# A change to a kernel

A Trainium2 kernel in raw Bass. Each change is traced through the code before it is run; then its result is given, and at the end why.

## The inputs

From the reference program:

~~~python
D_MODEL = 1024
BATCH = 1
SEQ = 128
DEPTH = 2
DEC_BATCH = 1
DEC_SEQ = 512
PAST_LEN = 128
GRID_W = 64
ROPE_THETA = 10000.0
NORM_EPS = 1e-6
Q_BLOCK = 128
NEG_INF = -1e30
DIFF_HEADS = 4
DIFF_QK_DIM = 64
DIFF_V_DIM = 2 * DIFF_QK_DIM
MLA_HEADS = 8
MLA_Q_RANK = 384
MLA_KV_RANK = 256
MLA_NOPE_DIM = 64
MLA_ROPE_DIM = 32
MLA_V_DIM = 64
AB_IN_SIZES = (DIFF_HEADS * 2 * DIFF_QK_DIM, DIFF_HEADS * 2 * DIFF_QK_DIM, DIFF_HEADS * DIFF_V_DIM,
               MLA_Q_RANK, MLA_KV_RANK, MLA_ROPE_DIM)
AB_IN = sum(AB_IN_SIZES)
AB_OUT = DIFF_HEADS * DIFF_V_DIM + MLA_HEADS * MLA_V_DIM
SWA_HEADS = 16
SWA_KV_HEADS = 4
SWA_GROUP = SWA_HEADS // SWA_KV_HEADS
SWA_HEAD_DIM = 64
WINDOW = 128
SWA_OUT = SWA_HEADS * SWA_HEAD_DIM
SWA_IN = SWA_OUT + 2 * SWA_KV_HEADS * SWA_HEAD_DIM
N_EXPERTS = 16
N_GROUPS = 4
EXPERTS_PER_GROUP = N_EXPERTS // N_GROUPS
TOP_K = 2
D_EXPERT = 256
N_AB_LAYERS = (DEPTH + 1) // 2
N_SWA_LAYERS = DEPTH // 2
F32 = jnp.float32
~~~

The reference program's inputs, by name, type and shape:

~~~text
x_prompt: float32 [1, 128, 1024]
x_sample: float32 [1, 512, 1024]
cache_diff_k: float32 [1, 1, 128, 4, 2, 64]
cache_diff_v: float32 [1, 1, 128, 4, 128]
cache_mla_ckv: float32 [1, 1, 128, 256]
cache_mla_krope: float32 [1, 1, 128, 32]
cache_swa_k: float32 [1, 1, 128, 4, 64]
cache_swa_v: float32 [1, 1, 128, 4, 64]
c: float32 [1, 1024]
c_ctx: float32 [1024]
ada_w: float32 [2, 1024, 6144]
ada_b: float32 [2, 6144]
norm1_g: float32 [2, 1024]
norm2_g: float32 [2, 1024]
final_norm_g: float32 [1024]
ab_w_in: float32 [1, 1024, 2208]
diff_lambda: float32 [1, 4, 64]
diff_subln_g: float32 [1, 128]
mla_q_norm_g: float32 [1, 384]
mla_w_qb: float32 [1, 384, 768]
mla_kv_norm_g: float32 [1, 256]
mla_w_kvb: float32 [1, 256, 1024]
ab_w_out: float32 [1, 1024, 1024]
swa_w_in: float32 [1, 1024, 1536]
swa_sink: float32 [1, 16]
swa_w_out: float32 [1, 1024, 1024]
router_w: float32 [1024, 16]
router_bias: float32 [16]
moe_w_gate: float32 [2, 16, 1024, 256]
moe_w_up: float32 [2, 16, 1024, 256]
moe_w_down: float32 [2, 16, 256, 1024]
~~~

## The kernel

This version passes the check below. Parts that the changes do not touch are left out, as marked.

~~~python
import math
from contextlib import ExitStack
import numpy as np
import concourse.bass as bass
from concourse import mybir
F32 = mybir.dt.float32
I32 = mybir.dt.int32
ALU = mybir.AluOpType
ACT = mybir.ActivationFunctionType
AX_X = mybir.AxisListType.X
P = 128
D = 1024
KC = D // P
MT = 5
# ... lines 15 to 17 left out
NKEY = KT * P
AB_IN = 2208
QL, CKV, KR = 384, 256, 32
# ... lines 21 to 27 stand in the diff
SWA_IN = 1536
KB = 256
(C_ID, C_TRI, C_ONE, C_M1, C_M2, C_C64, C_S64, C_C32, C_S32, C_THR, C_IOTA, C_LE, C_CODE, C_TOK, C_SCL,
 NCONST) = np.cumsum([0, P, P, P, P, P, 256, 256, P, P, 80, NT * E, E * E, 4, MT, 1]).tolist()
def constants():
# ... lines 33 to 36 left out
    c[:, C_ONE:C_ONE + P] = 1.0
# ... lines 38 to 51 left out
    c[:, C_THR:C_THR + 80] = np.tile(np.arange(MT) * P, E)
    c[:, C_IOTA:C_IOTA + NT * E] = np.repeat(np.arange(NT), E)
    c[:, C_LE:C_LE + E * E] = (np.arange(E)[None, :] <= np.arange(E)[:, None]).reshape(-1)
# ... lines 55 to 81 left out
def build(nc, x_prompt, x_sample, cache_diff_k, cache_diff_v, cache_mla_ckv, cache_mla_krope, cache_swa_k,
          cache_swa_v, c_s, c_ctx, ada_w, ada_b, norm1_g, norm2_g, final_norm_g, ab_w_in, diff_lambda,
          diff_subln_g, mla_q_norm_g, mla_w_qb, mla_kv_norm_g, mla_w_kvb, ab_w_out, swa_w_in, swa_sink,
          swa_w_out, router_w, router_bias, moe_w_gate, moe_w_up, moe_w_down, consts,
          y_prompt, y_sample, new_diff_k, new_diff_v, new_mla_ckv, new_mla_krope, new_swa_k, new_swa_v):
    with ExitStack() as ctx:
# ... lines 88 to 100 left out
        ps = ctx.enter_context(nc.psum_tensor("ps", [P, 8, 512], F32))
        X = sb("x_rows", [P, MT * D])
        H = sb("region_h", [P, 20 * KB])
        A = sb("region_a", [P, 80 * KB])
        B = sb("region_b", [P, 48 * KB])
        ST = sb("region_st", [P, 12 * KB])
        G = sb("region_g", [P, 8 * KB])
        cst = sb("cst", [P, NCONST])
        def view(region, at, *dims):
            v = region[:, at:at + int(np.prod(dims))]
            names = "abcd"[:len(dims)]
            if len(dims) > 1:
                v = v.rearrange(f"p ({' '.join(names)}) -> p {' '.join(names)}", **dict(zip(names[1:], dims[1:])))
            return v
        ident = cst[:, C_ID:C_ID + P]
        tri = cst[:, C_TRI:C_TRI + P]
        ones = cst[:, C_ONE:C_ONE + P]
# ... lines 118 to 120 left out
        hT = view(H, 0, KC, MT * P)
        w_in = view(A, 0, KC, AB_IN)
        qaT = view(A, KC * AB_IN, 4, MT * P)
        qbT = view(A, 0, MH, MT * P)
        kbT = view(A, 20 * KB, MH, NKEY)
# ... lines 126 to 132 stand in the diff
        krT = view(B, 17 * KB + 1920, NKEY)
        ckvT = view(B, 17 * KB + 1920 + 768, 2, NKEY)
        kaT = view(B, 34 * KB, 4, NKEY)
        w_abo = view(B, 0, KC, D)
        qsT = view(B, 0, 8, MT * P)
        ksT = view(B, 20 * KB, 4, NKEY)
        vs = view(B, 32 * KB, KT, 256)
        wg = [view(B, s * 24 * KB, KC, F) for s in range(2)]
        wu = [view(B, s * 24 * KB + 8 * KB, KC, F) for s in range(2)]
        wd = [view(B, s * 24 * KB + 16 * KB, 2, D) for s in range(2)]
        yc = [view(B, i * 4 * KB, D) for i in range(2 * MT)]
        radd = [view(ST, i * P, P) for i in range(2)]
# ... lines 145 to 151 stand in the diff
        rtmp = view(ST, 4 * KB, 512)
        rtmp2 = view(ST, 6 * KB, 512)
        qlrow = view(ST, 8 * KB, QL)
        cvrow = view(ST, 8 * KB + QL, CKV + KR)
        qbrow = [view(ST, 0, 768), view(ST, 8 * KB, 768)]
        qsrow = view(ST, 0, D)
        ksrow = view(ST, 8 * KB, 4, 2, 64)
        prow = [view(ST, i * 644, 644) for i in range(2)]
        pT = [view(ST, 1288 + i * 640, MT, P) for i in range(2)]
        xn = [view(G, i * D, D) for i in range(2)]
        gate = xn
        bc = [view(A, at * KB, 4, D) for at in (56, 0)]
        xg = [[view(A, at * KB + i * D, D) for i in range(2)] for at in (72, 16)]
        xgT = [[view(A, at * KB + i * D, KC, P) for i in range(2)] for at in (48, 24)]
        yr = [view(H, i * D, D) for i in range(2)]
        aT = [view(H, 8 * KB + i * 2 * P, 2 * P) for i in range(2)]
        ebuf = [view(H, 10 * KB + i * 2 * P, 2 * P) for i in range(2)]
        rt = [12 * KB]
        def route_tmp(*dims):
            at = rt[0]
            rt[0] += int(np.prod(dims))
            assert rt[0] <= 20 * KB
# ... lines 174 to 178 left out
        tot, cum, pref, slot = (route_tmp(MT, E) for _ in range(4))
        cnt, ntile, ends, starts = (route_tmp(E) for _ in range(4))
        thr_hit = route_tmp(E, MT)
        le_hit = route_tmp(E, E)
        cache_k = sb("cache_k_rows", [P, 512])
        cache_c = view(ST, 8 * KB + QL + CKV + KR, CKV + KR)
# ... lines 185 to 187 left out
        cin = sb("cond_in", [P, 2, KC])
        cex = sb("cond_exp", [P, 2, KC])
        csil = sb("cond_silu", [P, 2, KC])
        gcols = sb("gain_cols", [P, 4])
        rw = sb("router_w_sb", [P, KC, E])
        rbias = sb("router_bias_sb", [P, E])
# ... lines 194 to 206 left out
        scores = sb("scores", [P, MT, E])
        wsel = sb("wsel", [P, 4, MT])
        slots = sb("slots", [P, 2, MT], I32)
        eidf = sb("eid_f", [P, NT])
        eidi = sb("eid_i", [P, NT], I32)
        idrow = sb("slot_rows", [P, P])
        idall = sb("slot_ids", [P, NT], I32)
        idt = [sb(f"slot_ids_now{i}", [P, 1], I32) for i in range(2)]
        ada_rows = scratch("ada_rows", [2, 2, 6 * D])
        h2_dram = scratch("h2_rows", [MT * P, D])
        slot_dram = scratch("slot_tokens", [NT * P, 1])
        y_dram = scratch("expert_rows", [NT * P, D])
        ld_cst, ld_c, ld_x, ld_x2, ld_small, ld_mod = (sem(n) for n in ("ld_cst", "ld_c", "ld_x", "ld_x2", "ld_small", "ld_mod"))
        ld_ada = [sem(f"ld_ada{i}") for i in range(3)]
# ... lines 221 to 270 left out
        ld_wswa, ld_scache, zeroed, ld_fg = (sem(n) for n in ("ld_wswa", "ld_scache", "zeroed", "ld_fg"))
        s_filled = sem("s_filled")
        s_adaev, s_adatr = sem("s_adaev"), sem("s_adatr")
        s_cexp, s_csil, s_adamm, s_adac, s_adat, s_adar, s_adast, s_adat2, s_adacol = (
            sem(n) for n in ("s_cexp", "s_csil", "s_adamm", "s_adac", "s_adat", "s_adar", "s_adast", "s_adat2", "s_adacol"))
# ... lines 276 to 284 left out
        s_mt, s_gu, s_dn, s_xea, s_xed, s_ex, s_mc, s_act, s_yea, s_yed, s_idc, s_comb = (
# ... lines 286 to 290 left out
        s_yw = [[sem(f"s_yw{b}_l{l}") for b in range(2)] for l in range(2)]
        s_yc = [Repeated(f"s_yc{m}", 32) for m in range(MT)]
        s_fss, s_fvar, s_fr, s_fy, s_fout = (sem(n) for n in ("s_fss", "s_fvar", "s_fr", "s_fy", "s_fout"))
# ... lines 294 to 299 stand in the diff
        def cond(m):
            return 1 if m == PROMPT else 0
# ... lines 302 to 328 left out
        ada_src = ada_w.rearrange("l (p k) n -> l p k n", k=KC)
        kp = "(k p) n -> p k n"
        block = ctx.enter_context(nc.Block())
        @block.sync
        def _(sp):
            sp.dma_start(cst[:], consts).then_inc(ld_cst, 16)
            sp.dma_start(cin[:, 0, :], c_s.rearrange("a (p k) -> p (a k)", k=KC)).then_inc(ld_c, 16)
# ... lines 336 to 357 stand in the diff
                    sp.dma_start(wkvb[:, k, t * 512:(t + 1) * 512].rearrange("p (h d) -> p h d", d=64),
                                 mla_w_kvb[0, k * P:(k + 1) * P, :].rearrange("p (h t d) -> p h t d", t=2, d=64)[:, :, t, :])\
# ... lines 360 to 368 stand in the diff
            load_rows(gate, 0, 2, ld_gate.sem)
            sp.wait_ge(s_abrow, MT)
# ... lines 371 to 378 left out
            sp.dma_start(w_abo, ab_w_out[0].rearrange(kp, p=P)).then_inc(ld_wout.sem, 16)
# ... lines 380 to 383 left out
            for l in range(2):
                if l == 0:
                    for w, j in enumerate((4, 3)):
# ... lines 387 to 393 stand in the diff
                    for t in range(2):
                        sp.dma_start(cache_k.rearrange("p (h t d) -> p h t d", t=2, d=64)[:, :, t, :],
# ... lines 396 to 401 stand in the diff
                    sp.dma_start(new_swa_v.rearrange("a b s h d -> s (a b h d)"), vs[:, PROMPT_KT, :]).then_inc(s_swout, 16)
                    sp.wait_ge(s_swp, 3 * MT)
                    for w, j in enumerate((4, 3)):
                        load_rows([bc[1][:, 2 * w, :], bc[1][:, 2 * w + 1, :]], 1, j, ld_bc.sem)
                    sp.wait_ge(s_swout, 32)
                for m in range(MT):
# ... lines 408 to 413 stand in the diff
                    return sp.value_load(eidi[0:1, bass.ds(t, 1)], min_val=0, max_val=E - 1)
                def weights(e, b, down):
                    todo = ((wd[b], moe_w_down),) if down else ((wg[b], moe_w_gate), (wu[b], moe_w_up))
                    for dst, src in todo:
                        sp.dma_start(dst, src[l][bass.ds(e, 1), :, :].rearrange("e (k p) n -> p (e k) n", p=P))\
                            .then_inc((s_wd if down else s_wgu)[l][b], 16)
                def expert_rows_out(i, b):
                    t = 2 * i + b
                    sp.wait_ge(s_yea[l], t + 3)
                    sp.wait_ge(s_yed[l], t + 3)
                    sp.dma_start(y_dram[bass.ds(t * P, P), :], yr[b]).then_inc(s_yw[l][b], 16)
                sp.wait_ge(s_ids.sem, s_ids.at(l, 1))
                for b in range(2):
# ... lines 427 to 442 stand in the diff
            sp.dma_start(bc[1][:, 0, :], row_bc(final_norm_g.rearrange("(a d) -> a d", a=1))).then_inc(ld_fg, 16)
            for m in range(MT):
# ... lines 445 to 450 left out
        def _(act):
            for q in range(4):
                act.dma_start(w_in[:, 2 * q:2 * q + 2, :], ab_w_in[0].rearrange(kp, p=P)[:, 2 * q:2 * q + 2, :])\
# ... lines 454 to 484 left out
            def ada_rows_out(l):
                for i in range(12 * l, 12 * l + 12):
# ... lines 487 to 497 stand in the diff
                kt = PROMPT_KT if m == PROMPT else m
                nc.scalar.activation(kaT[:, :, kt * P:(kt + 1) * P], ps[:, 1, :].rearrange("p (c t) -> p c t", c=4),
                                     ACT.Copy).then_inc(s_abta, 1)
                act.wait_ge(s_abt, 4 * m + 3)
                for k in range(3):
                    ins = nc.scalar.activation(qlT[:, k, m * P:(m + 1) * P], ps[:, 2, k * P:(k + 1) * P], ACT.Copy,
                                               scale=gcols[:, k:k + 1])
                ins.then_inc(s_abta, 1)
            for m in range(MT):
# ... lines 507 to 520 left out
                nc.scalar.activation(qlrow, ps[:, 4 + n % 4, 0:QL], ACT.Copy, scale=rstd[:, 8:9]).then_inc(s_aba, 1)
                nc.scalar.activation(cvrow[:, 0:CKV], ps[:, 4 + (n + 1) % 4, 0:CKV], ACT.Copy, scale=rstd[:, 9:10])
                nc.scalar.activation(cvrow[:, CKV:], ps[:, 4 + (n + 1) % 4, CKV:CKV + KR], ACT.Copy).then_inc(s_aba, 1)
                act.wait_ge(s_abp, n + 5)
                kt = PROMPT_KT if m == PROMPT else m
                nc.scalar.activation(vd[:, kt, :], ps[:, 4 + (n + 4) % 4, :], ACT.Copy).then_inc(s_aba, 1)
            ab_transposed(MT - 1)
            act.wait_ge(s_abt, 4 * MT + 1)
            nc.scalar.activation(kaT[:, :, CACHE_KT * P:(CACHE_KT + 1) * P], ps[:, 1, :].rearrange("p (c t) -> p c t", c=4),
                                 ACT.Copy).then_inc(s_abta, 1)
            act.wait_ge(s_about, 64)
            act.wait_ge(s_abt, 4 * MT + 2)
            def qb_transposed(m):
                act.wait_ge(s_qbt, 2 * m + 2)
                nc.scalar.activation(qbT[0:MQ, 4:8, m * P:(m + 1) * P],
                                     ps[0:MQ, (m % 2) * 2 + 1, :].rearrange("p (c t) -> p c t", c=4), ACT.Copy)\
                    .then_inc(s_qbta, 1)
            for j in range(2 * MT):
                m, half = divmod(j, 2)
# ... lines 540 to 542 left out
                nc.scalar.activation(qbrow[m % 2][:, half * 384:(half + 1) * 384], ps[:, 4 + j % 4, 0:384], ACT.Copy)\
# ... lines 544 to 547 left out
            for kt in range(KT):
                act.wait_ge(s_kvp, 2 * kt + 1)
                nc.scalar.activation(vb[:, kt, :], ps[:, 4 + (2 * kt) % 4, :], ACT.Copy).then_inc(s_kva, 1)
            def attention(l):
                U = units[l]
                n = len(U)
                for i in range(n + 5):
# ... lines 555 to 564 left out
                    if 1 <= i <= n:
# ... lines 566 to 568 left out
                        nc.scalar.activation(pT[(i - 1) % 2][:, 0:w, :],
                                             ps[:, 4, 0:w * P].rearrange("p (c t) -> p c t", c=w), ACT.Copy)\
                            .then_inc(s_ta.sem, 1)
                    if i >= 5 and i % 2:
# ... lines 573 to 577 left out
                        if kind == "diff":
                            ins = nc.scalar.activation(dst, ps[:, 7, 0:P], ACT.Copy, scale=lam[:, 5:6])
                        else:
                            ins = nc.scalar.activation(dst, ps[:, 7, 0:P], ACT.Copy)
                        ins.then_inc(s_xe.sem, 1)
            def norm2(l):
                for m in range(MT + 2):
# ... lines 585 to 590 left out
                    if 1 <= m <= MT:
                        act.wait_ge(s_n2t.sem, s_n2t.at(l, m))
                        nc.scalar.activation(xgT[l][(m - 1) % 2][:, 0:4, :],
                                             ps[:, 4, :].rearrange("p (c t) -> p c t", c=4), ACT.Copy)\
                            .then_inc(s_n2a.sem, 1)
                    if m >= 2:
                        act.wait_ge(s_rt.sem, s_rt.at(l, m - 1))
                        nc.scalar.activation(scores[:, m - 2, :], ps[:, 6, 0:E], ACT.Exp, scale=-1.0)\
                            .then_inc(s_rx.sem, 1)
            def experts(l):
                def gathered(i, b):
                    t = 2 * i + b
                    act.wait_ge(s_mt[l], t + 1)
                    nc.scalar.activation(xgT[l][b][:, 0:4, :], ps[:, 0, :].rearrange("p (c t) -> p c t", c=4),
                                         ACT.Copy).then_inc(s_xea[l], 1)
                    act.wait_ge(s_gu[l], t + 1)
                    nc.scalar.activation(ebuf[b], ps[:, 2 + b, 0:2 * P], ACT.Exp, scale=-1.0).then_inc(s_ex[l], 1)
                def out_rows(i, b):
                    act.wait_ge(s_dn[l], 2 * i + b + 1)
                    act.wait_ge(s_yw[l][b], 16 * i + 16)
                    nc.scalar.activation(yr[b][:, 0:512], ps[:, 4 + 2 * b, :], ACT.Copy).then_inc(s_yea[l], 1)
                for b in range(2):
# ... lines 613 to 630 stand in the diff
            norm1_evac(1)
            def sw_transposed(m, kt):
                if kt != CACHE_KT:
                    act.wait_ge(s_swt, 3 * m + 1)
                    nc.scalar.activation(qsT[:, 0:4, m * P:(m + 1) * P], ps[:, 0, :].rearrange("p (c t) -> p c t", c=4),
                                         ACT.Copy).then_inc(s_swta, 1)
# ... lines 637 to 639 left out
                nc.scalar.activation(ksT[:, :, kt * P:(kt + 1) * P], ps[:, 2, :].rearrange("p (c t) -> p c t", c=4),
                                     ACT.Copy).then_inc(s_swta, 1)
# ... lines 642 to 654 left out
                    act.wait_ge(s_fss, m)
                nc.scalar.activation(junk, x_rows[:, m, :], ACT.Square, accum_out=ss[:, m:m + 1]).then_inc(s_fss, 1)
# ... lines 657 to 667 stand in the diff
                pool.wait_ge(ready, value)
                nc.gpsimd.tensor_tensor(rstd[:, at:at + n], var[:, at:at + n], mhalf[:, at:at + n], ALU.pow)\
# ... lines 670 to 673 left out
            def after_attention(l):
# ... lines 675 to 682 left out
                pool.dma_start(idrow[0:NT, :], slot_dram.rearrange("(t p) o -> t (p o)", p=P)).then_inc(s_idl.sem, 16)
# ... lines 684 to 686 left out
                def gather(t, b, n):
                    nc.gpsimd.tensor_copy(idt[b][:], idall[:, bass.ds(t, 1)]).then_inc(s_idc[l], 1)
                    pool.wait_ge(s_idc[l], n)
                    pool.sem_inc(s_idseen, 1)
                    pool.indirect_dma_start(xg[l][b], None, h2_dram, bass.IndirectOffsetOnAxis(idt[b][:], 0))\
                        .then_inc(s_xg[l][b], 16)
                for b in range(2):
                    gather(b, b, b + 1)
                with pool.Fori(0, NP - 1) as i:
# ... lines 696 to 703 stand in the diff
                                                bass.IndirectOffsetOnAxis(slots[:, w, m:m + 1], 0))\
                            .then_inc(s_yc[m].sem, 16)
# ... lines 706 to 719 left out
        def _(dve):
# ... lines 721 to 731 left out
            tt(csil[:], cin[:], cex[:], ALU.mult).then_inc(s_csil, 1)
# ... lines 733 to 745 left out
            variance(0, MT, D, out=s_var.sem)
            def ada(l):
# ... lines 748 to 754 stand in the diff
                                                    op0=ALU.add, op1=ALU.add))
                tt(arow[l][0:96, :], arow[l][0:96, :], rmul[l][0:96, :], ALU.mult).then_inc(s_adar, 1)
                dve.wait_ge(s_adat2, l + 1)
                nc.vector.tensor_copy(ada_cols[l][:], ps[:, 4 + l, 0:96]).then_inc(s_adacol, 1)
# ... lines 759 to 762 left out
            def norm1(l):
                for m in range(MT + 1):
                    if m < MT:
                        normed(l, m)
                    if m:
                        dve.wait_ge(s_n1t.sem, s_n1t.at(l, m))
                        for k in range(4, KC):
                            ins = ts(hT[:, k, (m - 1) * P:m * P], ps[:, ((m - 1) % 2) * 2 + 1, (k - 4) * P:(k - 3) * P],
                                     acolumn(l, m - 1, 1, k), acolumn(l, m - 1, 0, k), ALU.mult, ALU.add)
                        ins.then_inc(s_n1d.sem, 1)
# ... lines 773 to 780 stand in the diff
                co, si = tab(C_C64 if dim == 64 else C_C32), tab(C_S64 if dim == 64 else C_S32)
                n = heads * dim
                t = rtmp[:, 0:n].rearrange("p (h d) -> p h d", h=heads)
                t2 = rtmp2[:, 0:n].rearrange("p (h d) -> p h d", h=heads)
                link(tt(t, src, co, ALU.mult),
                     tt(t2[:, :, 0::2], src[:, :, 1::2], si[:, :, 0::2], ALU.mult),
                     tt(t2[:, :, 1::2], src[:, :, 0::2], si[:, :, 1::2], ALU.mult))
# ... lines 788 to 796 left out
            for m in range(MT):
# ... lines 798 to 803 left out
                for o, row in ((0, qrow), (1, krow)):
# ... lines 805 to 807 left out
                    src = ps[:, 4 + (n + 2 + o) % 4, :]
                    if m == PROMPT:
                        ins = nc.vector.tensor_copy(row, src)
                    else:
                        v = "p (h d) -> p h d"
                        ins = rope(row.rearrange(v, d=64), src.rearrange(v, d=64), m, 64, 8)
# ... lines 814 to 841 left out
            for i in range(8):
                n = 2 * i + 1 if i < 6 else 6 + i
                p, piece = divmod(i, 2)
# ... lines 845 to 946 left out
            def route(l):
# ... lines 948 to 976 left out
                link(nc.vector.tensor_copy(cum, ps[:, 7, 0:80].rearrange(v, e=E)),
                     nc.vector.tensor_copy(tot, ps[:, 7, 80:160].rearrange(v, e=E)),
# ... lines 979 to 983 left out
                link(tt(thr_hit, cnt.unsqueeze(2).broadcast_to([P, E, MT]),
                        cst[:, C_THR:C_THR + 80].rearrange("p (e k) -> p e k", e=E), ALU.is_gt))
                link(nc.vector.tensor_reduce(ntile, thr_hit, AX_X, ALU.add))
                link(tt(le_hit, ntile.unsqueeze(1).broadcast_to([P, E, E]),
                        cst[:, C_LE:C_LE + E * E].rearrange("p (e k) -> p e k", e=E), ALU.mult))
# ... lines 989 to 991 left out
                link(tt(slot, cum, starts.unsqueeze(1).broadcast_to([P, MT, E]), ALU.add))
# ... lines 993 to 996 left out
                hit = yr[0][:, 0:NT * E].rearrange("p (t e) -> p t e", e=E)
                link(tt(hit, ends.unsqueeze(1).broadcast_to([P, NT, E]),
                        cst[:, C_IOTA:C_IOTA + NT * E].rearrange("p (t e) -> p t e", e=E), ALU.is_le))
                link(nc.vector.tensor_reduce(eidf[:], hit, AX_X, ALU.add))
                link(ts(eidf[:], eidf[:], float(E - 1), None, ALU.min))
                nc.vector.tensor_copy(eidi[:], eidf[:]).then_inc(s_slots.sem, 1)
                dve.wait_ge(s_idt.sem, s_idt.at(l, 1))
                nc.vector.tensor_copy(idall[:], ps[:, 3, 0:NT]).then_inc(s_ids.sem, 1)
            def experts(l):
                def gathered(i, b):
                    t = 2 * i + b
                    dve.wait_ge(s_mt[l], t + 1)
                    nc.vector.tensor_copy(xgT[l][b][:, 4:8, :], ps[:, 1, :].rearrange("p (c t) -> p c t", c=4))\
                        .then_inc(s_xed[l], 1)
                    dve.wait_ge(s_ex[l], t + 1)
                    ts(ebuf[b], ebuf[b], 1.0, None, ALU.add).then_inc(s_mc[l], 1)
                    dve.wait_ge(s_mc[l], 3 * t + 1)
                    nc.vector.reciprocal(ebuf[b], ebuf[b]).then_inc(s_mc[l], 1)
                    dve.wait_ge(s_mc[l], 3 * t + 2)
                    tt(ebuf[b], ps[:, 2 + b, 0:2 * P], ebuf[b], ALU.mult).then_inc(s_mc[l], 1)
                    dve.wait_ge(s_mc[l], 3 * t + 3)
                    tt(aT[b], ps[:, 2 + b, 2 * P:4 * P], ebuf[b], ALU.mult).then_inc(s_act[l], 1)
                def out_rows(i, b):
                    dve.wait_ge(s_dn[l], 2 * i + b + 1)
                    dve.wait_ge(s_yw[l][b], 16 * i + 16)
# ... lines 1022 to 1035 stand in the diff
                    a, b = yc[2 * m], yc[2 * m + 1]
                    dve.wait_ge(s_yc[m].sem, s_yc[m].at(l, 32))
                    link(ts(a, a, wsel[:, 0, m:m + 1], None, ALU.mult))
                    link(nc.vector.scalar_tensor_tensor(out=a, in0=b, scalar=wsel[:, 1, m:m + 1], in1=a,
                                                        op0=ALU.mult, op1=ALU.add))
                    link(tt(a, a, gate[cond(m)], ALU.mult))
                    tt(x_rows[:, m, :], x_rows[:, m, :], a, ALU.add).then_inc(s_comb[l], 1)
            prow_a, prow_b = view(ST, 0, 512), view(ST, 512, 512)
            dve.wait_ge(s_about, 64)
# ... lines 1045 to 1056 stand in the diff
                    .then_inc(s_swtd, 1)
            v = "p (h d) -> p h d"
            for m in range(MT):
                for o in range(3):
# ... lines 1061 to 1067 left out
                    src = ps[:, 4 + n % 4, :]
                    if o < 2:
                        row = qsrow[:, o * 512:(o + 1) * 512]
                        if m == PROMPT:
                            ins = nc.vector.tensor_copy(row, src)
                        else:
                            ins = rope(row.rearrange(v, d=64), src.rearrange(v, d=64), m, 64, 8)
# ... lines 1075 to 1077 left out
                    ks = src[:, 0:256].rearrange(v, d=64)
# ... lines 1079 to 1082 left out
                    link(nc.vector.tensor_copy(vs[:, kt, :], src[:, 256:512]),
# ... lines 1084 to 1101 left out
        @block.tensor
        def _(pe):
# ... lines 1104 to 1131 stand in the diff
                    if m >= 2:
                        pe.wait_ge(s_n1a.sem, s_n1a.at(l, m - 1))
                        pe.wait_ge(s_n1d.sem, s_n1d.at(l, m - 1))
                    for k in range(KC):
                        ins = nc.tensor.transpose(ps[:, (m % 2) * 2 + k // 4, (k % 4) * P:(k % 4 + 1) * P],
                                                  xn[m % 2][:, k * P:(k + 1) * P], ident)
# ... lines 1138 to 1148 stand in the diff
                    return
                m, o = divmod(n - 4, 5)
# ... lines 1151 to 1154 left out
            def ab_transposes(m, q, k, ql, cv):
# ... lines 1156 to 1158 left out
                for bank, row, n in ((0, q, 4), (1, k, 4), (2, ql, 3)):
                    if row is None:
                        continue
                    for c in range(n):
                        ins = nc.tensor.transpose(ps[:, bank, c * P:(c + 1) * P], row[:, c * P:(c + 1) * P], ident)
                    ins.then_inc(s_abt, 1)
                for c in range(2):
                    nc.tensor.transpose(ps[:, 3, c * P:(c + 1) * P], cv[:, c * P:(c + 1) * P], ident)
                nc.tensor.transpose(ps[0:KR, 3, 2 * P:3 * P], cv[:, CKV:CKV + KR], ident).then_inc(s_abt, 1)
# ... lines 1168 to 1170 left out
            for m in range(MT):
                for o, grp in enumerate(AB_ORDER):
# ... lines 1173 to 1175 left out
                    for k in range(KC):
                        ins = mm(ps[:, 4 + n % 4, 0:w], hT[:, k, m * P:(m + 1) * P], w_in[:, k, at:at + w],
                                 start=(k == 0), stop=(k == KC - 1))
# ... lines 1179 to 1190 left out
            def qb_transposes(m):
# ... lines 1192 to 1195 left out
                for h in range(MH):
                    ins = nc.tensor.transpose(ps[0:MQ, (m % 2) * 2 + h // 4, (h % 4) * P:(h % 4 + 1) * P],
                                              qbrow[m % 2][:, h * MQ:(h + 1) * MQ], ident)
                    if h % 4 == 3:
                        ins.then_inc(s_qbt, 1)
            for m in range(MT + 1):
                if m < MT:
                    for half in range(2):
# ... lines 1204 to 1206 left out
                        for k in range(3):
                            ins = mm(ps[:, 4 + j % 4, 0:384], qlT[:, k, m * P:(m + 1) * P],
# ... lines 1209 to 1240 left out
            def attention(l):
                U = units[l]
                n = len(U)
                for i in range(n + 5):
                    if i < n:
# ... lines 1246 to 1248 left out
                        for col, kt, w in pieces(u[3]):
                            ins = mm(ps[:, 2 * (i % 2) + col // 512, col % 512:col % 512 + w * P], q_of(l, u),
                                     k_of(l, u, kt, w), start=True, stop=True)
                        ins.then_inc(s_s.sem, 1)
                    if 1 <= i <= n:
# ... lines 1254 to 1259 left out
                        for j in range(len(U[u][3])):
                            ins = nc.tensor.transpose(ps[:, 4 + j // 4, (j % 4) * P:(j % 4 + 1) * P],
                                                      prow[u % 2][:, j * P:(j + 1) * P], ident)
                        ins.then_inc(s_t.sem, 1)
                    if 2 <= i <= n + 1:
# ... lines 1265 to 1271 left out
                        for j, kt in enumerate(kts):
                            ins = mm(ps[:, 6, 0:v_width(U[u])], pT[u % 2][:, j, :], v_of(l, U[u], kt),
                                     start=(j == 0), stop=(j == len(kts) - 1))
                        ins.then_inc(s_o.sem, 1)
                    if i >= 5 and i % 2:
# ... lines 1277 to 1280 left out
                        nc.tensor.transpose(ps[:, 7, 0:P], orow[:, j % 2, :], ident).then_inc(s_x.sem, 1)
            def out_and_router(l, w_out):
                pe.wait_ge(s_xe.sem, s_xe.at(l, len(units[l]) // 2))
                pe.wait_ge(ld_wout.sem, ld_wout.at(l, 16))
                for m in range(MT + 2):
                    if m < MT:
                        for half in range(2):
# ... lines 1288 to 1290 left out
                            for k in range(KC):
                                ins = mm(ps[:, j % 4, :], hT[:, k, m * P:(m + 1) * P],
                                         w_out[:, k, half * 512:(half + 1) * 512], start=(k == 0), stop=(k == KC - 1))
                            ins.then_inc(s_op.sem, 1)
                    if 1 <= m <= MT:
# ... lines 1296 to 1300 left out
                        for k in range(KC):
                            ins = nc.tensor.transpose(ps[:, 4 + k // 4, (k % 4) * P:(k % 4 + 1) * P],
                                                      xg[l][u % 2][:, k * P:(k + 1) * P], ident)
                        ins.then_inc(s_n2t.sem, 1)
                    if m >= 2:
# ... lines 1306 to 1310 left out
                        for k in range(KC):
                            ins = mm(ps[:, 6, 0:E], xgT[l][u % 2][:, k, :], rw[:, k, :], start=(k == 0), stop=(k == KC - 1))
                        ins.then_inc(s_rt.sem, 1)
                pe.wait_ge(s_mask.sem, s_mask.at(l, 1))
# ... lines 1315 to 1323 stand in the diff
                    pe.wait_ge(s_xg[l][b], 16 * i + 16)
                    if not (isinstance(t, int) and t == 0):
                        pe.wait_ge(s_xea[l], t)
                        pe.wait_ge(s_xed[l], t)
                    for k in range(KC):
                        ins = nc.tensor.transpose(ps[:, k // 4, (k % 4) * P:(k % 4 + 1) * P],
                                                  xg[l][b][:, k * P:(k + 1) * P], ident)
                    ins.then_inc(s_mt[l], 1)
                    pe.wait_ge(s_wgu[l][b], 32 * i + 32)
                    pe.wait_ge(s_xea[l], t + 1)
                    pe.wait_ge(s_xed[l], t + 1)
                    for q, w in enumerate((wg[b], wg[b], wu[b], wu[b])):
                        for k in range(KC):
                            ins = mm(ps[:, 2 + b, q * P:(q + 1) * P], w[:, k, (q % 2) * P:(q % 2 + 1) * P],
                                     xgT[l][b][:, k, :], start=(k == 0), stop=(k == KC - 1))
                    ins.then_inc(s_gu[l], 1)
                def down(i, b):
                    t = 2 * i + b
                    pe.wait_ge(s_wd[l][b], 16 * i + 16)
                    pe.wait_ge(s_act[l], t + 1)
                    pe.wait_ge(s_yea[l], t + 1)
                    pe.wait_ge(s_yed[l], t + 1)
                    for half in range(2):
                        for q in range(2):
                            ins = mm(ps[:, 4 + 2 * b + half, :], aT[b][:, q * P:(q + 1) * P],
# ... lines 1349 to 1362 stand in the diff
            norm1(1)
            def sw_transposes(m, q, k):
# ... lines 1365 to 1367 left out
                if q is not None:
                    for c in range(KC):
                        ins = nc.tensor.transpose(ps[:, c // 4, (c % 4) * P:(c % 4 + 1) * P], q[:, c * P:(c + 1) * P], ident)
                        if c % 4 == 3:
                            ins.then_inc(s_swt, 1)
                for c in range(4):
                    ins = nc.tensor.transpose(ps[:, 2, c * P:(c + 1) * P], k[:, c * P:(c + 1) * P], ident)
                ins.then_inc(s_swt, 1)
            krows = ksrow.rearrange("p h t d -> p (h t d)")
            pe.wait_ge(ld_wswa, 16)
            for m in range(MT):
                for o in range(3):
# ... lines 1380 to 1382 left out
                    for k in range(KC):
                        ins = mm(ps[:, 4 + n % 4, :], hT[:, k, m * P:(m + 1) * P], w_swa[:, k, o * 512:(o + 1) * 512],
                                 start=(k == 0), stop=(k == KC - 1))
# ... lines 1386 to 1398 left out
_INS = ['x_prompt', 'x_sample', 'cache_diff_k', 'cache_diff_v', 'cache_mla_ckv', 'cache_mla_krope', 'cache_swa_k',
        'cache_swa_v', 'c', 'c_ctx', 'ada_w', 'ada_b', 'norm1_g', 'norm2_g', 'final_norm_g', 'ab_w_in', 'diff_lambda',
        'diff_subln_g', 'mla_q_norm_g', 'mla_w_qb', 'mla_kv_norm_g', 'mla_w_kvb', 'ab_w_out', 'swa_w_in', 'swa_sink',
# ... lines 1402 to 1405 left out
def kernel(**inputs):
# ... lines 1407 to 1412 left out
    for name in _INS + ['consts']:
        a = constants() if name == 'consts' else _np.ascontiguousarray(inputs[name])
# ... lines 1415 to 1422 left out
~~~

## The check

Each version is built for the chip and then run in the instruction-level simulator with its race detector on. The run must end, and the outputs must be finite and agree with the reference within bounds. A version can fail by a data race, a semaphore race, a deadlock, NaN or inf, wrong values, a read of memory that it has not written, or a refusal by the build. The simulator fills memory that was never written with NaN and refuses most reads of bytes that still belong to an earlier tile.

## Change 1, to the kernel above

~~~diff
--- before.py
+++ after.py
@@ -21,7 +21,7 @@
 MH, NOPE, MQ = 8, 64, 96
 E, F = 16, 256
 NG, EPG = 4, 4
-NT = 2 * -(-((MT * P * 2 + E * (P - 1)) // P) // 2)
+NT = (MT * P * 2 + E * (P - 1)) // P
 EPS = 1e-6
 NEG = -1e30
 LAMBDA_INIT = 0.8 - 0.6 * math.exp(-0.3 * 0)
@@ -126,7 +126,7 @@
         vb = view(A, 44 * KB, KT, 512)
         w_swa = view(A, 0, KC, SWA_IN)
         w_swao = view(A, 48 * KB, KC, D)
-        ada_ring = [view(B, i * 16 * KB, KC, 512) for i in range(3)]
+        ada_ring = [[view(R, i * 16 * KB, KC, 512) for i in range(3)] for R in (B, A)]
         wqb = view(B, 0, 3, 768)
         wkvb = view(B, 9 * KB, 2, 1024)
         qlT = view(B, 17 * KB, 3, MT * P)
@@ -145,7 +145,7 @@
         rmul = [view(ST, (2 + i) * P, P) for i in range(2)]
         arow = [view(ST, (4 + i) * P, P) for i in range(2)]
         acol = [view(ST, (6 + i) * P, 96) for i in range(2)]
-        ada_out = [view(A, KC * AB_IN + i * 512, 512) for i in range(2)]
+        ada_out = [[view(A, KC * AB_IN + i * 512, 512) for i in range(2)], [view(ST, 8 * KB + i * 512, 512) for i in range(2)]]
         junk = view(ST, 4 * KB, D)
         qrow = view(ST, 0, 512)
         krow = view(ST, 2 * KB, 512)
@@ -294,6 +294,7 @@
         chain_d = sem("dve_chain")
         s_idseen = sem("s_idseen")
         NP = NT // 2
+        assert NT % 2 == 1
         AB_ORDER = [3, 4, 0, 1, 2]
         AB_COLS = [(0, 512), (512, 512), (1024, 512), (1536, QL), (1536 + QL, CKV + KR)]
         scale_of = {"diff": 64 ** -0.5, "mla": MQ ** -0.5, "swa": 64 ** -0.5}
@@ -336,22 +337,23 @@
             sp.dma_start(cin[:, 1, :], c_ctx.rearrange("(p k) -> p k", k=KC)).then_inc(ld_c, 16)
             sp.dma_start(x_rows[:, 0:4, :], x_sample.rearrange("a (m p) d -> p (a m) d", p=P)).then_inc(ld_x, 16)
             sp.dma_start(x_rows[:, 4, :], x_prompt.rearrange("a p d -> p (a d)")).then_inc(ld_x, 16)
-            sp.wait_ge(s_filled, 2)
-            for l in range(2):
+            def ada_addends(l):
                 for q in range(2):
                     sp.dma_start(radd[l][48 * q:48 * q + 48, :], ada_b[l].rearrange("(j p) -> j p", p=P)).then_inc(ld_mod, 16)
-                    for j, g in ((1, norm1_g), (4, norm2_g)):
+                    for j, n, g in ((0, 1, None), (1, 1, norm1_g), (2, 2, None), (4, 1, norm2_g), (5, 1, None)):
                         at = 48 * q + 8 * j
-                        sp.dma_start(rmul[l][at:at + 8, :], g[l].rearrange("(j p) -> j p", p=P)).then_inc(ld_mod, 16)
-            for i in range(24):
-                l, n = divmod(i, 12)
-                if i >= 3:
-                    sp.wait_ge(s_adamm, i - 2)
-                sp.dma_start(ada_ring[i % 3], ada_src[l][:, :, n * 512:(n + 1) * 512]).then_inc(ld_ada[i % 3], 16)
-                if n == 5 and l == 1:
-                    sp.wait_ge(s_adar, 1)
-                    sp.dma_start(ada_rows[0].rearrange("q (j p) -> (q j) p", p=P), arow[0][0:96, :]).then_inc(s_adast, 16)
-            sp.wait_ge(s_adamm, 24)
+                        src = consts[0:8 * n, C_ONE:C_ONE + P] if g is None else g[l].rearrange("(j p) -> j p", p=P)
+                        sp.dma_start(rmul[l][at:at + 8 * n, :], src).then_inc(ld_mod, 16)
+            def ada_weights(l, first, end):
+                for i in range(12 * l + first, 12 * l + end):
+                    if i >= 3:
+                        sp.wait_ge(s_adamm, i - 2)
+                    sp.dma_start(ada_ring[l][i % 3], ada_src[l][:, :, (i - 12 * l) * 512:(i - 12 * l + 1) * 512])\
+                        .then_inc(ld_ada[i % 3], 16)
+            ada_weights(0, 0, 3)
+            ada_addends(0)
+            ada_weights(0, 3, 12)
+            sp.wait_ge(s_adamm, 12)
             sp.dma_start(wqb, mla_w_qb[0].rearrange(kp, p=P)).then_inc(ld_lat, 16)
             for k in range(2):
                 for t in range(2):
@@ -360,9 +362,9 @@
                         .then_inc(ld_lat, 16)
             sp.wait_ge(s_n1t.sem, s_n1t.at(0, MT))
             sp.dma_start(vd[:, CACHE_KT, :], cache_diff_v.rearrange("a b s h d -> s (a b h d)")).then_inc(ld_vcache, 16)
-            sp.wait_ge(s_adar, 2)
-            sp.dma_start(ada_rows[1].rearrange("q (j p) -> (q j) p", p=P), arow[1][0:96, :]).then_inc(s_adast, 16)
-            sp.wait_ge(s_adast, 32)
+            sp.wait_ge(s_adar, 1)
+            sp.dma_start(ada_rows[0].rearrange("q (j p) -> (q j) p", p=P), arow[0][0:96, :]).then_inc(s_adast, 16)
+            sp.wait_ge(s_adast, 16)
             def load_rows(dst, l, j, s):
                 for q in range(2):
                     sp.dma_start(dst[q], row_bc(ada_rows[l, q:q + 1, j * D:(j + 1) * D])).then_inc(s, 16)
@@ -387,7 +389,8 @@
                         load_rows([bc[0][:, 2 * w, :], bc[0][:, 2 * w + 1, :]], 0, j, ld_bc.sem)
                     sp.wait_ge(s_s.sem, s_s.at(0, len(units[0])))
                     sp.wait_ge(s_o.sem, s_o.at(0, len(units[0])))
-                    sp.dma_start(w_swa, swa_w_in[0].rearrange(kp, p=P)).then_inc(ld_wswa, 16)
+                    ada_weights(1, 0, 3)
+                    ada_addends(1)
                 else:
                     sp.wait_ge(s_comb[0], MT)
                     sp.dma_start(w_swao, swa_w_out[0].rearrange(kp, p=P)).then_inc(ld_wout.sem, 16)
@@ -396,6 +399,7 @@
                                      cache_swa_k.rearrange("a b s h d -> s (a b h) d")).then_inc(ld_scache, 16)
                     sp.dma_start(vs[:, CACHE_KT, :], cache_swa_v.rearrange("a b s h d -> s (a b h d)")).then_inc(ld_scache, 16)
                     sp.wait_ge(s_n1t.sem, s_n1t.at(1, MT))
+                    sp.wait_ge(s_adast, 32)
                     load_rows(gate, 1, 2, ld_gate.sem)
                     sp.wait_ge(s_swrow, MT)
                     sp.dma_start(new_swa_k.rearrange("a b s h d -> s (a b h) d"), ksrow[:, :, 0, :]).then_inc(s_swout, 16)
@@ -408,6 +412,8 @@
                     sp.wait_ge(s_h2.sem, s_h2.at(l, m + 1))
                     sp.dma_start(h2_dram[m * P:(m + 1) * P, :], xg[l][m % 2]).then_inc(s_h2st[m % 2].sem, 16)
                 load_rows(gate, l, 5, ld_gate2.sem)
+                if l == 0:
+                    ada_weights(1, 3, 12)
                 sp.wait_ge(s_slots.sem, s_slots.at(l, 1))
                 sp.wait_ge(s_op.sem, s_op.at(l, 2 * MT))
                 def expert_of(t):
@@ -427,16 +433,25 @@
                     e = expert_of(b)
                     weights(e, b, False)
                     weights(e, b, True)
+                def next_weights(i, b):
+                    e = expert_of(2 * i + 2 + b)
+                    sp.wait_ge(s_gu[l], 2 * i + b + 1)
+                    weights(e, b, False)
+                    sp.wait_ge(s_dn[l], 2 * i + b + 1)
+                    weights(e, b, True)
+                if l == 0:
+                    sp.wait_ge(s_adamm, 24)
+                    sp.dma_start(w_swa, swa_w_in[0].rearrange(kp, p=P)).then_inc(ld_wswa, 16)
+                    sp.wait_ge(s_adar, 2)
+                    sp.dma_start(ada_rows[1].rearrange("q (j p) -> (q j) p", p=P), arow[1][0:96, :]).then_inc(s_adast, 16)
                 with sp.Fori(0, NP - 1) as i:
                     for b in range(2):
-                        e = expert_of(2 * i + 2 + b)
-                        sp.wait_ge(s_gu[l], 2 * i + b + 1)
-                        weights(e, b, False)
-                        sp.wait_ge(s_dn[l], 2 * i + b + 1)
-                        weights(e, b, True)
+                        next_weights(i, b)
                         expert_rows_out(i, b)
+                next_weights(NP - 1, 0)
                 for b in range(2):
                     expert_rows_out(NP - 1, b)
+                expert_rows_out(NP, 0)
             sp.wait_ge(s_swp, 3 * MT)
             sp.wait_ge(s_n2d.sem, s_n2d.at(1, MT))
             sp.wait_ge(s_h2.sem, s_h2.at(1, MT))
@@ -487,11 +502,10 @@
                     act.wait_ge(s_adamm, i + 1)
                     if i >= 2:
                         act.wait_ge(s_adatr, i - 1)
-                    nc.scalar.activation(ada_out[i % 2][0:2, :], ps[0:2, 6 + i % 2, :], ACT.Copy).then_inc(s_adaev, 1)
+                    nc.scalar.activation(ada_out[l][i % 2][0:2, :], ps[0:2, 4 + i % 2, :], ACT.Copy).then_inc(s_adaev, 1)
             ada_rows_out(0)
             act.wait_ge(s_adacol, 1)
             norm1_evac(0)
-            ada_rows_out(1)
             act.wait_ge(ld_small, 9 * 16)
             def ab_transposed(m):
                 act.wait_ge(s_abt, 4 * m + 2)
@@ -613,18 +627,17 @@
                     act.sem_inc(s_yw[l][b], 16)
                 act.sem_inc(s_yea[l], 2)
                 gathered(0, 0)
-                with act.Fori(0, NP - 1) as i:
+                with act.Fori(0, NP) as i:
                     gathered(i, 1)
                     out_rows(i, 0)
                     gathered(i + 1, 0)
                     out_rows(i, 1)
-                gathered(NP - 1, 1)
-                out_rows(NP - 1, 0)
-                out_rows(NP - 1, 1)
+                out_rows(NP, 0)
             attention(0)
             act.wait_ge(s_t.sem, s_t.at(0, len(units[0])))
             act.wait_ge(s_o.sem, s_o.at(0, len(units[0])))
             norm2(0)
+            ada_rows_out(1)
             experts(0)
             act.wait_ge(s_comb[0], MT)
             square_sums(1)
@@ -657,11 +670,8 @@
         @block.gpsimd
         def _(pool):
             nc.gpsimd.memset(mhalf[:], -0.5).then_inc(s_filled, 1)
-            for l in range(2):
-                ins = nc.gpsimd.memset(rmul[l], 1.0)
-            ins.then_inc(s_filled, 1)
             nc.gpsimd.memset(idrow[0:NT, :], 0.0).then_inc(s_filled, 1)
-            pool.wait_ge(s_filled, 3)
+            pool.wait_ge(s_filled, 2)
             pool.dma_start(slot_dram.rearrange("(t p) o -> t (p o)", p=P), idrow[0:NT, :]).then_inc(zeroed, 16)
             pool.wait_ge(zeroed, 16)
             def inverse_root(at, n, ready, value, done):
@@ -696,8 +706,10 @@
                     for b in range(2):
                         pool.wait_ge(s_mt[l], 2 * i + b + 1)
                         gather(2 * i + 2 + b, b, 2 * i + 3 + b)
+                pool.wait_ge(s_mt[l], NT - 2)
+                gather(NT - 1, 0, NT)
                 for b in range(2):
-                    pool.wait_ge(s_yw[l][b], 16 * NP + 16)
+                    pool.wait_ge(s_yw[l][b], 16 * (NP + 2 - b))
                 for m in range(MT):
                     for w in range(2):
                         pool.indirect_dma_start(yc[2 * m + w], None, y_dram,
@@ -748,7 +760,7 @@
                 dve.wait_ge(s_adatr, 12 * (l + 1))
                 nc.vector.tensor_copy(acol[l], ps[:, l, 0:96]).then_inc(s_adac, 1)
                 dve.wait_ge(s_adat, l + 1)
-                dve.wait_ge(ld_mod, 12 * 16)
+                dve.wait_ge(ld_mod, 12 * 16 * (l + 1))
                 dve.wait_ge(ld_cst, 16)
                 link(nc.vector.scalar_tensor_tensor(out=arow[l][0:96, :], in0=ps[0:96, 2 + l, 0:P],
                                                     scalar=cst[0:96, C_SCL:C_SCL + 1], in1=radd[l][0:96, :],
@@ -773,8 +785,7 @@
             ada(0)
             dve.wait_ge(s_rstd.sem, s_rstd.at(0, 1))
             norm1(0)
-            ada(1)
-            dve.wait_ge(s_adast, 32)
+            dve.wait_ge(s_adast, 16)
             def rope(dst, src, m, dim, heads, done=None):
                 def tab(c):
                     return cst[:, c + m * dim:c + (m + 1) * dim].unsqueeze(1).broadcast_to([P, heads, dim])
@@ -1022,14 +1033,12 @@
                     nc.vector.tensor_copy(yr[b][:, 512:D], ps[:, 5 + 2 * b, :]).then_inc(s_yed[l], 1)
                 dve.sem_inc(s_yed[l], 2)
                 gathered(0, 0)
-                with dve.Fori(0, NP - 1) as i:
+                with dve.Fori(0, NP) as i:
                     gathered(i, 1)
                     out_rows(i, 0)
                     gathered(i + 1, 0)
                     out_rows(i, 1)
-                gathered(NP - 1, 1)
-                out_rows(NP - 1, 0)
-                out_rows(NP - 1, 1)
+                out_rows(NP, 0)
             def combine(l):
                 dve.wait_ge(ld_gate2.sem, ld_gate2.at(l, 32))
                 for m in range(MT):
@@ -1045,12 +1054,14 @@
             attention(0)
             out_and_norm2(0)
             route(0)
+            ada(1)
             experts(0)
             combine(0)
             dve.wait_ge(s_ss.sem, s_ss.at(1, MT))
             variance(0, MT, D, out=s_var.sem)
             dve.wait_ge(s_rstd.sem, s_rstd.at(1, 1))
             norm1(1)
+            dve.wait_ge(s_adast, 32)
             def sw_transposed(m):
                 dve.wait_ge(s_swt, 3 * m + 2)
                 nc.vector.tensor_copy(qsT[:, 4:8, m * P:(m + 1) * P], ps[:, 1, :].rearrange("p (c t) -> p c t", c=4))\
@@ -1104,28 +1115,30 @@
             mm = nc.tensor.matmul
             pe.wait_ge(s_csil, 1)
             pe.wait_ge(ld_cst, 16)
-            def ada(l):
-                for n in range(13):
+            def ada(l, first, end):
+                for n in range(first, end):
                     i = 12 * l + n
                     if n < 12:
                         pe.wait_ge(ld_ada[i % 3], 16 * (i // 3 + 1))
                         if i >= 2:
                             pe.wait_ge(s_adaev, i - 1)
                         for k in range(KC):
-                            ins = mm(ps[0:2, 6 + i % 2, :], csil[:, :, k], ada_ring[i % 3][:, k, :],
+                            ins = mm(ps[0:2, 4 + i % 2, :], csil[:, :, k], ada_ring[l][i % 3][:, k, :],
                                      start=(k == 0), stop=(k == KC - 1))
                         ins.then_inc(s_adamm, 1)
                     if n:
                         pe.wait_ge(s_adaev, i)
                         for j in range(4):
                             at = 4 * (n - 1) + j
-                            ins = nc.tensor.transpose(ps[:, l, at:at + 49:48], ada_out[(i - 1) % 2][0:2, j * P:(j + 1) * P],
-                                                      ident[0:2, 0:2])
+                            ins = nc.tensor.transpose(ps[:, l, at:at + 49:48],
+                                                      ada_out[l][(i - 1) % 2][0:2, j * P:(j + 1) * P], ident[0:2, 0:2])
                         ins.then_inc(s_adatr, 1)
+            def ada_finish(l):
                 pe.wait_ge(s_adac, l + 1)
                 nc.tensor.transpose(ps[0:96, 2 + l, 0:P], acol[l], ident).then_inc(s_adat, 1)
                 pe.wait_ge(s_adar, l + 1)
                 nc.tensor.transpose(ps[:, 4 + l, 0:96], arow[l][0:96, :], ident[0:96, 0:96]).then_inc(s_adat2, 1)
+                pe.wait_ge(s_adacol, l + 1)
             def norm1(l):
                 for m in range(MT):
                     pe.wait_ge(s_xn.sem, s_xn.at(l, m + 1))
@@ -1138,11 +1151,9 @@
                     ins.then_inc(s_n1t.sem, 1)
                 pe.wait_ge(s_n1a.sem, s_n1a.at(l, MT))
                 pe.wait_ge(s_n1d.sem, s_n1d.at(l, MT))
-            ada(0)
-            pe.wait_ge(s_adacol, 1)
+            ada(0, 0, 13)
+            ada_finish(0)
             norm1(0)
-            ada(1)
-            pe.wait_ge(s_adacol, 2)
             pe.wait_ge(ld_win, 64)
             def ab_bank_free(n):
                 if n < 4:
@@ -1315,9 +1326,15 @@
                 m80 = mask.rearrange("p m g e -> p (m g e)")
                 mm(ps[:, 7, 0:80], tri, m80, start=True, stop=True)
                 mm(ps[:, 7, 80:160], ones, m80, start=True, stop=True).then_inc(s_cnt.sem, 1)
+                if l == 0:
+                    ada(1, 0, 5)
                 pe.wait_ge(s_idl.sem, s_idl.at(l, 16))
                 nc.tensor.transpose(ps[:, 3, 0:NT], idrow[0:NT, :], ident[0:NT, 0:NT]).then_inc(s_idt.sem, 1)
+                if l == 0:
+                    ada(1, 5, 13)
                 pe.wait_ge(s_ids.sem, s_ids.at(l, 1))
+                if l == 0:
+                    ada_finish(1)
             def experts(l):
                 def gathered(i, b):
                     t = 2 * i + b
@@ -1349,14 +1366,12 @@
                                      wd[b][:, q, half * 512:(half + 1) * 512], start=(q == 0), stop=(q == 1))
                     ins.then_inc(s_dn[l], 1)
                 gathered(0, 0)
-                with pe.Fori(0, NP - 1) as i:
+                with pe.Fori(0, NP) as i:
                     gathered(i, 1)
                     down(i, 0)
                     gathered(i + 1, 0)
                     down(i, 1)
-                gathered(NP - 1, 1)
-                down(NP - 1, 0)
-                down(NP - 1, 1)
+                down(NP, 0)
             attention(0)
             out_and_router(0, w_abo)
             experts(0)
~~~

### Trace

Step 1. Inventory, in diff order.
- NT changes from 26 to 25 (3312 // 128). NP drops from 13 to 12, with an odd assertion.
- `ada_ring[l]`: layer 0 in B, layer 1 in A, 48*KB each. `ada_out[1]` moves to ST 2048..3072.
- SP: `ada_addends(l)` on `ld_mod`, with ones from `consts`. `ada_weights` is split, the wait on `s_filled` goes, and `s_adast` stores are split.
- SP: the `w_swa` load moves after `s_adamm` 24. A tail is added for tile 24.
- ACT: evacuation reads banks 4/5, and `ada_rows_out(1)` follows `norm2(0)`. Expert loops run NP trips plus one `out_rows`.
- Pool: the `rmul` memsets go, `s_filled` is 2, a tail gather is added, and the `s_yw` totals change.
- DVE: `ada(1)` follows `route(0)`, `ld_mod` is scaled by layer, and `s_adast` waits are split.
- PE: ada is split 0..5, 5..13 and finish, inside the router. Expert loops are reshaped.

Step 2. Is 25 tiles enough? There are 1280 assignments over 16 experts. The sum of ceilings is at most (1280 + 16*127)/128 = 25.875, so 25. `slot_dram`, `y_dram`, `eidi`, `idall`, `C_IOTA` and `hit` (400 columns) all take their size from NT. The `idrow[0:NT]` transpose is 25 x 128 against a 25 x 25 identity, and lands in `ps[:, 3, 0:25]`. Capacity holds.

Step 3. PE expert loop. Order: t=0; trip 0 has gathered 1, down 0, gathered 2, down 1. Trip 11 has gathered 23, down 22, gathered 24, down 23. Then `down(NP, 0)` is tile 24. ACT and DVE follow the same order, so all 25 tiles are handled once.

Step 4. Do the producers reach tile 24? Pool gathers 0 and 1, then 2..23 for i=0..10, then waits `s_mt` >= 23 and gathers 24. `s_xg[l][0]` reaches 13*16 = 208, which is 16*12+16. `s_mt` 23 means tile 22 has left `xg[0]`. SP loads weights for 0, 1, 2..23, then `next_weights(NP - 1, 0)` is tile 24, waiting on `s_gu` and `s_dn` at 23. `s_wgu[0]` reaches 13*32 = 416 and PE wants 32*12+32 = 416. `s_wd[0]` reaches 208, as wanted.

Step 5. Can that tail deadlock? SP waits for `s_dn` 23, which is `down(11,0)`, before storing tile 22. That down needs `s_yea` >= 23, being 2 initial plus 21 tiles, through tile 20. `out_rows(10,0)` needs `s_yw[0]` >= 176, and 16 plus stores 0..9 gives 176. The down therefore runs. `down(11,1)` needs `s_yea` 24, which `out_rows(10,1)` supplies. `out_rows(12,0)` needs `s_yw[0]` 208: 16 plus 12 stores, the last being `expert_rows_out(11, 0)`, which needs only tile 22 evacuated. Nothing circles.

Step 6. Final stores. Even tiles give 13 stores: 16+208 = 224 = 16*(12+2). Odd tiles give 12: 208 = 16*(12+1). Pool waits for exactly these totals before the `yc` gathers overwrite B, so the last weights there have been consumed.

Step 7. Addend counts. Each half has one radd and five rmul DMAs, so 12 per layer, and 192*(l+1) is exact. Row groups 0, 1, 2-3, 4 and 5 cover all 48 rows. `consts[0:16, C_ONE:...]` is 16 x 128 ones, the shape of the two-group destination. The removed memset thus loses no bytes. `s_filled` now has two printed increments and Pool waits for 2; SP's old wait protected only those memsets.

Step 8. Region A while layer 1's ring loads. Ring is 0..48*KB; it overlaps `qbT`, `kbT` and part of `vb`. SP first waits for the last `s_s` and the last `s_o` of attention 0, covering Q/K and V reads. `xgT[0]` is at 48..56, `bc[0]` at 56..72, `xg[0]` at 72..80: disjoint. `w_swa` reuses 0..48 only after `sp.wait_ge(s_adamm, 24)`.
In B, `wqb` waits on `s_adamm` 12, the last read of ring 0.

Step 9. Ring counters. i=12..14 wait `s_adamm` 10..12; i=15 waits 13; i=23 waits 21. PE's `16 * (i // 3 + 1)` runs on across layers and matches. Each slot has one load in flight, so the sharing hazard between two DMAs on one semaphore does not arise.

Step 10. Does the new interleaving deadlock? PE `ada(1,0,5)` needs i up to 16. SP issues 15 and 16 after the h2 stores, before its `s_slots` wait; ACT has left `norm2(0)`, whose PE inputs precede this. SP then stops at `s_adamm` 15 until `ada(1,5,13)`, which needs `s_idl`. Its printed producer is Pool, after DVE's slots; DVE got `s_cnt` before ada. DVE's `s_ids` needs only `s_idt`, issued before `ada(1, 5, 13)`. DVE `ada(1)` then pairs with `ada_finish(1)`. No cycle in the printed lines.

Step 11. PSUM. Matmuls at i=12,13 write banks 4/5. Norm2's reads of these by ACT and DVE precede the last router matmul, which consumes `xgT`. Bank 1's out-projection was consumed before the mask existed. Bank 3: DVE reads `ps[:, 3, 0:NT]`, and PE waits `s_ids` before `ada_finish(1)` writes there. Bank 7 holds the counts, which the old banks 6/7 would have hit; 4/5 avoid it. The finish transpose into bank 5 follows all `s_adaev`. The Trainium skill (PSUM page) makes any two engines on one bank and quadrant a collision; each pair here has a wait. The wait on `s_adacol` 2 keeps experts off banks 1, 3 and 5.

Step 12. ST. `ada_out[1]` overlaps `pT[1]` (1928..2568), but ACT waits for the last `s_o`. `radd[1]` (128..256) and `rmul[1]` (384..512) overlap `prow`; `s_o` follows every `prow` transpose. One question stays: `prow_a` is ST 0..512, defined just before `attention(0)`. If `out_and_norm2` uses it as scratch, nothing printed orders the addend DMA against it. Its uses are left out, so this remains unproven.

Step 13. Row stores. `arow[0]` is stored after `s_adar` 1, and DVE waits `s_adast` 16 before rope and krow writes reach ST 512. `arow[1]` is stored after `s_adar` 2, and DVE waits 32 before `qsrow`. SP waits 32 before reading `ada_rows[1]`. `ada_cols[1]` reaches ACT's `norm1_evac(1)` through DVE order, `s_xn` and `s_n1t`, and PE's wait on `s_adacol` links DVE's own reads.

Step 14. Weighing. No fault follows from printed lines. The riskiest access is the early `ada_addends(1)` into ST; the waits on `s_s` and `s_o` close it against attention, while the hidden use of `prow_a` would make it a data race. Bank 3 reuse is closed by `pe.wait_ge(s_ids.sem, ...)`. The forecast is a pass, with that race as the main alternative.

Verdict before the run: it passes the check (chance of passing: 66 in 100).

### Result

The version failed with a data race.

~~~text
RaceCondition: Single-core race (core 0)
WRITE(region_st) without proper synchronization with prior op WRITE(region_st) that updates ld_mod to 208, but this WRITE only waited on ld_mod >= 192. The prior op is SDMA packets on HWDGE queue of SP (qSPDynamicHW) engines 0,1,2,3,4,5,6,7,8,9,10,11,12,13,14,15 (#52 on engine 0).
Prior Instruction I-129 :  SP DMACopy out=[dt.float32@region_st_set+128:[[3072, 48], [1, 128]]] in=[dt.float32@in_ada_b_dram_set+6144:[[128, 48], [1, 128]]] queue=qSPDynamicHW mode=Copy oob_is_err=True cce_op=AluOpType.bypass single_packet=False ant_dge_precooked=True  update:S[ld_mod]+=16
Current Instruction I-3647 : DVE TensorTensor wait:S[s_outproj]>=1 out=[dt.float32@region_st_set:[[3072, 128], [1, 512]]] in=[dt.float32@ps_set:[[4096, 128], [1, 512]], dt.float32@region_g_set:[[2048, 128], [1, 512]]] op=AluOpType.mult  update:S[s_outevac]++1
~~~

## Trying a fix

Step 12's open question is the fault: `ld_mod` 208 is the first `radd[1]` DMA, 192 DVE's `ada(0)` wait, and I-3647's 512 columns at `region_st` 0 fit `prow_a`. The DMAs must follow layer 0's scratch uses; after the h2 loop, SP has `s_h2` for all `MT` tiles.

~~~diff
--- before.py
+++ after.py
@@ -391,5 +391,4 @@
                     sp.wait_ge(s_o.sem, s_o.at(0, len(units[0])))
                     ada_weights(1, 0, 3)
-                    ada_addends(1)
                 else:
                     sp.wait_ge(s_comb[0], MT)
@@ -414,4 +413,5 @@
                 load_rows(gate, l, 5, ld_gate2.sem)
                 if l == 0:
+                    ada_addends(1)
                     ada_weights(1, 3, 12)
                 sp.wait_ge(s_slots.sem, s_slots.at(l, 1))
~~~

Each h2 tile likely depends on its finished residual sum, so the last `s_h2` also orders the DMAs after the reads of `prow_a` and `prow_b`. The total stays 384, and DVE still waits for it in `ada(1)`. SP issues the addends before any wait on `s_adamm` 13, so no cycle appears. The remaining risk is an unprinted use of ST 2048..3072 by the output stage, against `ada_out[1]`, or a hidden PSUM overlap. A pass is more likely. Chance of passing: 83 in 100.

The patched version passed the check.

The pass confirms that loading the addends after the h2 loop cures the fault in the simulator; the patched version was not run on a chip. It does not prove the guess at left-out lines that `s_h2` follows every read of `prow_a` and `prow_b`. "The DMAs must follow" is too strong: separate bytes would also do. The patch gives up only the addends' early load; layer 1's first three ring loads stay early.

## Why change 1 failed

By the Trainium skill's DMA page, a DMA has landed only at its full semaphore count. In the passing kernel `ada(1)` ran before `attention(0)`, and its wait for `12 * 16` covered both layers' six DMAs each. A DVE wait for the full count before the scratch write would not help on its own, since the write to `prow_a` would then overwrite addends that `ada(1)` still reads. A chip would be harmed: either DVE destroys landed addends, or a late DMA lands in `prow_a` (not run).

The trace in hindsight. Step 12 reached the right place but left it as "unproven", and step 14 forecast a pass on the assumption that no DVE write to `prow_a` falls between `ada_addends(1)` and `ada(1)`.

The writing line is left out, but printed code weighed heavily against that assumption. `prow_a, prow_b = view(ST, 0, 512), view(ST, 512, 512)` stands in the DVE block directly before `attention(0)` and `out_and_norm2(0)`, and no printed line uses it elsewhere. Its 512 columns match one half of the output projection. The only printed DVE wait above 192 on `ld_mod` is `12 * 16 * (l + 1)` in `ada(1)`, after `route(0)`.

Step 12 also asked only about ordering the DMA. It did not ask whether the addends must survive from their load to `ada(1)`, which makes the overlap faulty when the load comes before the scratch writes. The patched version loads them after the h2 loop instead.

Step 10 has one wrong number, which does no harm. `ada(1, 0, 5)` brings `s_adamm` to 17, so SP passes its waits for 15, 16 and 17, issues loads up to i=19, and stops at i=20 on `s_adamm` 18, not 15. `ada(1, 5, 13)` still releases it, so the finding of no deadlock stands. The 25-tile tails, the `s_yw` totals and the addend counts hold on recount.

To carry over. When a load and its consumer move later past other phases, list every view of the same region used between them, including views defined far from the allocation block, and check that the load is ordered after every earlier use of its bytes, and that the loaded bytes are not overwritten until the consumer has read them.
